# A change to a kernel

A Trainium2 kernel in raw Bass. Each change is traced through the code before it is run; then its result is given, and at the end why.

## The inputs

From the reference program:

~~~python
D_MODEL = 1024
BATCH = 1
SEQ = 256
DEPTH = 1
CTX_LEN = 256
GRID_W = 64
FOURIER_W = 512
FOURIER_GROUPS = 8
RWKV_W = D_MODEL - FOURIER_W
HEAD = 64
N_HEADS = RWKV_W // HEAD
N_DIR = 2
DECAY_RANK = 64
ICLR_RANK = 64
GATE_RANK = 128
D_FF = 2816
RWKV_PROJ_W = 3 * RWKV_W + N_DIR * DECAY_RANK + N_DIR * ICLR_RANK + GATE_RANK
PROJ_W = FOURIER_W + RWKV_PROJ_W
NORM_EPS = 1e-6
GN_EPS = 64e-5
KK_EPS = 1e-12
N_META = 16
Q_BLOCK = 128
EPS = 1e-6
A_HEADS = 8
A_HEAD_DIM = 64
A_QK_WIDTH = A_HEADS * 2 * A_HEAD_DIM
A_V_WIDTH = A_HEADS * 2 * A_HEAD_DIM
B_HEADS = 8
B_KV_HEADS = 2
B_GROUP = B_HEADS // B_KV_HEADS
B_HEAD_DIM = 128
B_Q_WIDTH = B_HEADS * B_HEAD_DIM
B_KV_WIDTH = B_KV_HEADS * B_HEAD_DIM
ROPE_THETA = 10000.0
SPLITS = (A_QK_WIDTH, A_QK_WIDTH, A_V_WIDTH, B_Q_WIDTH, B_KV_WIDTH, B_KV_WIDTH, D_MODEL, D_MODEL)
IN_WIDTH = sum(SPLITS)
N_EXPERTS = 16
EXPERT_FF = 512
CAPACITY_FACTOR = 2
_drawn_inputs = setup_inputs
def setup_inputs(seed=0):
    out = dict(first_inputs(seed))
    for name, value in second_inputs(seed + 1).items():
        if name != "x":
            out[name + "_2"] = value
    return out
def setup_inputs(seed=0):
    import zlib
    import numpy as np
    out = dict(_drawn_inputs(seed))
    spreads = {}
    factors = {'c_ctx': 2.788,
     'decay_w2': 8.0,
     'iclr_a2': 4.795,
     'k_k': 5.703,
     'k_a': 3.854,
     'gn_g': 5.808,
     'gn_b': 6.207,
     'fourier_g': 3.351,
     'ffn_conv_b': 4.426,
     'g_mix_2': 2.984,
     'lambda_q1_2': 8.0,
     'lambda_k1_2': 2.685,
     'g_subln_2': 4.588,
     'g_qnorm_2': 8.0,
     'g_knorm_2': 8.0,
     'g_ffn_2': 3.752}
    for name, (base, spread) in spreads.items():
        noise = np.random.default_rng([zlib.crc32(name.encode()), seed]).standard_normal(out[name].shape)
        drawn = base * np.exp(spread * noise) if base else spread * noise
        out[name] = jnp.asarray(drawn.astype(out[name].dtype))
    for name, factor in factors.items():
        out[name] = (out[name] * factor).astype(out[name].dtype)
    return out
~~~

## The kernel

This version passes the check below. Parts that the changes do not touch are left out, as marked.

~~~python
from contextlib import ExitStack
import math
import numpy as np
import concourse.bass as bass
from concourse import mybir
ALU = mybir.AluOpType
ACT = mybir.ActivationFunctionType
AX = mybir.AxisListType.X
F32 = mybir.dt.float32
P = 128
D = 1024
KD = D // P
TX = 256
TC = 256
TB = TX + TC
FW = 512
RW = 512
HEAD = 64
NJ = RW // P
# ... lines 20 to 25 left out
GN_EPS = 64e-5
# ... lines 27 to 35 left out
NE = 16
# ... lines 37 to 51 left out
def constant_tables():
    t = {}
    i = np.arange(P)
    t["ident"] = np.eye(P)
    t["ones"] = np.ones((P, P))
    t["pick"] = (i[:, None] % 32 == np.arange(2)[None, :]).astype(float)
    t["headones"] = (i[:, None] // 64 == i[None, :] // 64).astype(float)
    t["eye"] = (i[:, None] % 64 == np.arange(64)[None, :]).astype(float)
    row, col = i[:, None] % 64, np.arange(64)[None, :]
    same_8 = row // 8 == col // 8
    for d in range(2):
        strict = (row < col) if d == 0 else (row > col)
        t[f"near{d}"] = -1.0 * (strict & same_8)
        t[f"far{d}"] = -1.0 * (strict & ~same_8)
# ... lines 66 to 71 stand in the diff
    for name, f in (("chan_cos", np.cos), ("chan_sin", np.sin)):
        m = np.zeros((P, P))
        m[:64, :64] = m[64:, 64:] = f(ang)
        t[name] = m
    tt = np.arange(TX)
    ang = 2 * np.pi * (np.outer(tt, tt) % TX) / TX
    scale = 1.0 / math.sqrt(TX * g)
    for k in range(2):
        t[f"tok_cos{k}"] = np.cos(ang)[k * P:(k + 1) * P] * scale
        t[f"tok_sin{k}"] = -np.sin(ang)[k * P:(k + 1) * P] * scale
    rot = np.zeros((P, P))
    half, quarter = 64, 32
    for base in (0, half):
# ... lines 85 to 88 left out
    inv = (np.float32(10000.0) ** (-np.arange(0, half, 2, dtype=np.float32) / np.float32(half))).astype(np.float32)
    n = np.arange(TX)
    row = np.concatenate([np.zeros(META), n // GRID]).astype(np.float32)
    col = np.concatenate([np.zeros(META), n % GRID]).astype(np.float32)
# ... lines 93 to 100 left out
    for k, (q0, nq) in enumerate(QC):
        m = np.zeros((P, L))
# ... lines 103 to 106 left out
def placed(names_and_widths):
    at, out = 0, {}
    for n, w in names_and_widths:
        out[n] = (at, w)
        at += w
    return out, at
# ... lines 113 to 116 left out
PARAM_SIZES = [("ada_b", 48), ("norm1_g", 8), ("norm2_g", 8), ("conv", 36), ("w0", 8), ("a0", 8), ("k_k", 4),
               ("k_a", 4), ("r_k", 4), ("gn_g", 4), ("gn_b", 4), ("fourier_g", 4), ("ffn_conv", 9 * 44),
# ... lines 119 to 126 left out
class Places:
    def __init__(self, tensor, start, end):
        self.tensor, self.at, self.end = tensor, start, end
    def take(self, *shape):
        n = int(np.prod(shape))
        v = self.tensor[:, self.at:self.at + n]
        self.at += n
        assert self.at <= self.end, (self.at, self.end)
        if len(shape) == 2:
            return v.rearrange("p (a b) -> p a b", a=shape[0])
        if len(shape) == 3:
            return v.rearrange("p (a b c) -> p a b c", a=shape[0], b=shape[1])
        if len(shape) == 4:
            return v.rearrange("p (a b c d) -> p a b c d", a=shape[0], b=shape[1], c=shape[2])
        return v
class Tally:
# ... lines 143 to 147 left out
    def wait(self, engine):
        engine.wait_ge(self.sem, self.n)
class Unit:
    def __init__(self, diff, head, tile, first_map, out_head):
        self.diff, self.head, self.tile = diff, head, tile
# ... lines 153 to 162 left out
def two_blocks(nc, dram, out):
    with ExitStack() as ctx:
        mem = ctx.enter_context(nc.sbuf_tensor("mem", [P, (nc.sbuf_usable_end - nc.sbuf_base) // 64 * 16 - 16], F32))
        ps = ctx.enter_context(nc.psum_tensor("ps", [P, 8, 512], F32))
        sems = {}
        def S(name):
            if name not in sems:
                sems[name] = ctx.enter_context(nc.semaphore(name))
            return sems[name]
        def bank(b):
            return ps[:, b, :]
        total = mem.shape[1]
        whole = Places(mem, 0, total)
        ring_at = whole.at
        ring = [whole.take(WBLK) for _ in range(RING)]
        consts = whole.take(NCONST)
        whole.at = max(whole.at, RING * WBLK + CONST["headones"][0] + 3 * D + EFF)
# ... lines 180 to 188 left out
        tokens = whole.take(KD, TB)
        xres = tokens[:, :, TC:TB]
        arena = whole.at
        def cst(name):
            a, n = CONST[name]
            return consts[:, a:a + n]
        def prm(name, i=0, n=1):
            return params[:, PARAM[name] + i:PARAM[name] + i + n]
        ident = cst("ident")
        m1 = Places(mem, arena, total)
        h = m1.take(KD, TB)
        squares = m1.take(KD, TB)
        r = m1.take(NJ, TX)
        k = m1.take(NJ, TB)
        v = m1.take(NJ, TB)
        kk = m1.take(NJ, TB)
        four = m1.take(NJ, TX)
        cum = m1.take(2, NJ, TB)
        wd = m1.take(TB)
        ad = m1.take(TB)
        gd = m1.take(TX)
        y = m1.take(2, NJ, TX)
        root = m1.take(TB)
        rstd = m1.take(TB)
        gate_w = m1.take(RW)
        late_ada = m1.take(KD, PIECE)
        at_h = Places(mem, arena, total)
        spectrum = at_h.take(2, NJ, 2 * P)
        squares_f = at_h.take(NJ, TX)
        at_h.at = arena + KD * TB
        iclr = at_h.take(2, NJ, TB)
        at_cum = Places(mem, 16384 + arena, total)
        assert at_cum.at == arena + 2 * KD * TB + NJ * TX + 3 * NJ * TB + NJ * TX
        mod_rows = at_cum.take(2, 512)
        at_y = Places(mem, at_cum.at - 2 * 512 + 2 * NJ * TB + 2 * TB + TX, total)
# ... lines 224 to 227 left out
        ms = Places(mem, ring_at, ring_at + RING * WBLK)
# ... lines 229 to 232 left out
        assert ms.at == ring_at + WBLK
# ... lines 234 to 239 left out
        ms.at = ring_at + 3 * WBLK
        KW, KT = both(NJ, 2, C), both(NJ, 2, C)
        ZT, X, U = both(NJ, C), both(NJ, C), both(NJ, C)
        late_rows = ms.take(2, PIECE)
        VT = [tokens[:, i, 0:TC].rearrange("p (j c) -> p j c", j=NJ) for i in range(TB // C)]
        ST = [[x[:, d * TC:(d + 1) * TC].rearrange("p (j c) -> p j c", j=NJ) for d in range(2)] for x in (root, rstd)]
        SF = [wd[:, d * TC:(d + 1) * TC].rearrange("p (j c) -> p j c", j=NJ) for d in range(2)]
        root_f, rstd_f = wd[:, 0:TX], wd[:, TX:TB]
        fade = [[ad[:, 4 * (2 * i + d):4 * (2 * i + d) + NJ] for d in range(2)] for i in range(2)]
        mp = Places(mem, arena + 16384, total)
        rw = mp.take(NJ, TX)
# ... lines 251 to 256 stand in the diff
        g = mf.take(NG, TX)
        acc = mf.take(2, TX)
        sq_gained = mf.take(KD, TX)
        sq_meta = mf.take(KD, META)
        m2 = Places(mem, arena, total)
        H = m2.take(KD, L)
        u = m2.take(KD, L)
        late = m2.take(NCONST2)
# ... lines 265 to 269 left out
        lam4 = Places(mem, m2.at - 2 * L, total).take(4, 64)
        expert_at = m2.at
# ... lines 272 to 283 left out
        mx = Places(mem, arena - KD * TB, arena)
# ... lines 285 to 292 left out
        at_consts = Places(mem, RING * WBLK + CONST["headones"][0],
                           RING * WBLK + CONST["headones"][0] + 3 * D + EFF)
        utok = at_consts.take(3, D)
        hidT = at_consts.take(EFF // P, P)
        at_late = Places(mem, arena + 2 * KD * L, arena + 2 * KD * L + CONST2["slot"][0])
        hid = at_late.take(EFF)
        mt = Places(mem, arena + 2 * KD * L, arena + 2 * KD * L + CONST2["slot"][0])
        aff_e, left, above, equal, places = (mt.take(L) for _ in range(5))
        selT = u.rearrange("p k t -> p (k t)").rearrange("p (i t) -> p i t", i=NE // 2)
        me = Places(mem, expert_at, total)
# ... lines 303 to 306 left out
        sg = Places(mem, arena - KD * TB, arena)
# ... lines 308 to 316 left out
        at_selA = Places(mem, arena - KD * TB, arena - KD * TB + 3 * NE * SLOTS)
# ... lines 318 to 331 left out
        use = {b: S("ring%d" % (b % RING)) for b in range(RING)}
# ... lines 333 to 374 left out
        STEPS = TB // C
# ... lines 376 to 382 left out
        def free_bank(engine, name, n, banks=4):
# ... lines 384 to 397 left out
        def _(sp):
# ... lines 399 to 401 left out
            first = CONST["headones"][0]
# ... lines 403 to 435 left out
        def _(pe):
            mm = nc.tensor.matmul
# ... lines 438 to 510 left out
            def turn_values():
# ... lines 512 to 514 left out
                for q in range(4):
                    for i in (2 * q, 2 * q + 1):
                        for j in range(NJ):
                            for hp in (slice(0, 64), slice(64, 128)):
                                at = (i % 2) * NJ * C + j * C
# ... lines 520 to 552 left out
            def turn_piece(i, piece):
                pe.wait_ge(S("mod_rows_kept"), 2 * i + (W_IN + piece + 1))
                for c in range(2):
                    at = 256 + 4 * piece + 2 * c
                    last = mm(bank(7)[:, at:at + 2], late_rows[:, piece, c * P:(c + 1) * P], cst("pick"),
# ... lines 558 to 562 left out
            def heads(out, *terms):
                for j in range(NJ):
                    for i, (lhs, rhs) in enumerate(terms):
                        for hp in (slice(0, 64), slice(64, 128)):
                            last = mm(out[hp, j], lhs[hp, j], rhs[hp, j], start=i == 0, stop=i == len(terms) - 1)
# ... lines 568 to 622 left out
            def inverse_of_far(s):
                for d in range(2):
# ... lines 625 to 628 left out
                    for j in range(NJ):
                        for a in range(2):
                            for hp in (slice(0, 64), slice(64, 128)):
                                last = mm(o[hp, j, a, :], KW[d][hp, j, a, :], ident[hp, hp], start=True, stop=True)
# ... lines 633 to 672 left out
            dense_product("proj", None, None,
                          wait_rhs=lambda kc: pe.wait_ge(S("h_ready"), 2 * (kc + 1)),
                          width=lambda j: ((TB, lambda kc: h[:, kc, :]) if PROJ[j][0] in WIDE
                                           else (TX, lambda kc: h[:, kc, TC:TB])),
# ... lines 677 to 721 left out
            for j in range(NJ):
                pe.wait_ge(S("bonus_terms"), j + 1)
                mm(bank(j // 2)[:, (j % 2) * TX:(j % 2 + 1) * TX], cst("headones"), t4[:, j, :],
                   start=True, stop=True).then_inc(S("bonus_sums"), 1)
            pe.wait_ge(S("y_sum"), 1)
            for j in range(NJ):
                mm(bank(2 + j // 2)[:, (j % 2) * TX:(j % 2 + 1) * TX], cst("headones"), y[:, 0, j, :],
                   start=True, stop=True).then_inc(S("mean_sums"), 1)
            pe.wait_ge(S("lora_in"), 64)
            for j in range(NJ):
                mm(bank(4 + j // 2)[:, (j % 2) * TX:(j % 2 + 1) * TX], gate_w[:, j * P:(j + 1) * P], gd,
# ... lines 733 to 740 stand in the diff
                          after=lambda j: norm_sum("norm2", sq2, j - 1, KD, TX, 7) if j >= 1 else None)
            norm_sum("norm2", sq2, KD - 1, KD, TX, 7)
            pe.wait_ge(S("wout_taken"), KD)
            dense_product("up", lambda kc: h2[:, kc, :], TX,
                          wait_rhs=lambda kc: pe.wait_ge(S("h2_ready"), kc + 1),
                          wait_bank=lambda e, j: e.wait_ge(S("ffn_taps"), 8 * (j + 1)))
            def meta_sums():
                pe.wait_ge(S("norm_squares"), META_SQUARES)
                pe.wait_ge(S("down_taken"), 2)
                for c in range(KD):
                    mm(bank(5)[:, 0:META], cst("ones"), sq_meta[:, c, :], start=c == 0, stop=c == KD - 1)
            def final_sums(c):
                pe.wait_ge(S("norm_squares"), FINAL_SQUARES + 2 * c + 2)
                one = mm(bank(4)[:, 0:TX], cst("ones"), sq2[:, c, :], start=c == 0, stop=c == KD - 1)
                two = mm(bank(5)[:, META:L], cst("ones"), sq_gained[:, c, :], start=c == 0, stop=c == KD - 1)
# ... lines 756 to 758 left out
            for half in range(2):
                if half == 1:
                    pe.wait_ge(S("ffn_taps"), 8 * 2 * NG)
                for q in range(3):
                    b = W_DOWN + 3 * half + q
                    have_block(pe, b)
                    for c in range(4):
                        for kc in range(block_rows(b)):
                            if half == 0 and c == 0:
                                pe.wait_ge(S("ffn_mul"), 8 * q + kc + 1)
                            last = mm(bank(4 * (1 - half) + c)[:, 0:TX], block_view(b)[:, kc, c * P:(c + 1) * P],
# ... lines 770 to 775 left out
                        if half == 1 and q == 2 and c >= 1:
                            final_sums(3 + c)
                    if half == 1 and q == 0:
# ... lines 779 to 781 left out
                    if half == 1 and q == 1:
# ... lines 783 to 785 left out
            def rotate_heads(j):
                e = j - QK_NORM
                if 0 <= e < 10:
# ... lines 789 to 791 left out
                    mm(bank(4)[:, 0:L], cst("ones"), sqq[e % 2], start=True, stop=True).then_inc(S("head_sums"), 1)
                e -= 3
                if 0 <= e < 10:
# ... lines 795 to 800 left out
                    mm(bank(5 + e % 2)[:, 0:L], cst2("rotate"), src, start=True, stop=True).then_inc(S("qk_turned"), 1)
                e = j - V_TURN
                if 0 <= e < 10:
# ... lines 804 to 807 left out
                    for t, (t0, nt) in enumerate(QC):
                        last = nc.tensor.transpose(bank(7)[0:nt, t * P:(t + 1) * P], src[:, t0:t0 + nt], ident)
# ... lines 810 to 813 left out
            def gate_chunk(j):
# ... lines 815 to 822 left out
                for kc in range(KD):
                    last = mm(bank(gate_bank(j))[:, 0:L], w[:, kc, c * P:(c + 1) * P], u[:, kc, :], start=kc == 0, stop=kc == KD - 1)
                last.then_inc(S("proj2"), 1)
            def scores(n):
# ... lines 827 to 834 left out
                for m in range(2):
                    if un.diff:
                        a, b = qa[64 * m:64 * m + 64, un.head, q0:q0 + nq], ka[64 * m:64 * m + 64, un.head, :]
                    else:
                        a, b = qb[:, un.head + m, q0:q0 + nq], kb[:, un.head // 4, :]
                    last = mm(bank(2 * (n % 2) + m)[0:nq, 0:L], a, b, start=True, stop=True)
                last.then_inc(S("scores"), 1)
            def turn_weights(n):
                un = units[n]
                q0, nq = QC[un.tile]
                for m in range(un.maps):
# ... lines 846 to 851 left out
                    for t, (t0, nt) in enumerate(QC):
                        last = nc.tensor.transpose(bank(4 + w % 2)[0:nt, t * P:t * P + nq], ee[n % 3][0:nq, m, t0:t0 + nt],
                                                   ident[0:nq, 0:nq])
                    last.then_inc(S("weights_turned"), 1)
            def weigh_values(n):
                un = units[n]
                for m in range(un.maps):
# ... lines 859 to 866 left out
                    e = un.head if un.diff else 8 + un.head // 4
                    for t, (t0, nt) in enumerate(QC):
                        last = mm(bank(attended_bank(hd))[:, 0:L], V[0:nt, t, e, :], WT[hd % 2][0:nt, t, :], start=t == 0,
# ... lines 870 to 880 left out
            def head_sum(e):
# ... lines 882 to 884 left out
                mm(bank(4)[:, 0:L], cst("ones"), sqq[e % 2], start=True, stop=True).then_inc(S("head_sums"), 1)
# ... lines 886 to 898 left out
            for t, (t0, nt) in enumerate(QC):
                for kc in range(KD):
                    last = mm(bank(0)[0:nt, t * NE:(t + 1) * NE], u[:, kc, t0:t0 + nt], router[:, kc, :],
                              start=kc == 0, stop=kc == KD - 1)
            last.then_inc(routed("logits")[0], 1)
            for c in range(KD):
                if c >= 2:
                    pe.wait_ge(S("utok_kept"), c - 1)
                for t, (t0, nt) in enumerate(QC):
                    last = nc.tensor.transpose(bank(1 + c % 2)[0:nt, t * P:(t + 1) * P], u[:, c, t0:t0 + nt], ident)
                last.then_inc(routed("u_turned")[0], 1)
            pe.wait_ge(S("aff"), 1)
            for t, (t0, nt) in enumerate(QC):
                last = nc.tensor.transpose(bank(3)[0:NE, t0:t0 + nt], aff[0:nt, t, :], ident[0:nt, 0:nt])
            last.then_inc(routed("aff_turned")[0], 1)
            pe.wait_ge(S("places"), 1)
            for t, (t0, nt) in enumerate(QC):
                last = nc.tensor.transpose(bank(4)[0:nt, t * NE:(t + 1) * NE], places[0:NE, t0:t0 + nt],
                                           ident[0:NE, 0:NE])
# ... lines 918 to 964 left out
            for i in range(NE // 2):
# ... lines 966 to 976 left out
                for f in range(4):
                    last = nc.tensor.transpose(bank(2)[:, f * P:(f + 1) * P], hid[:, f * P:(f + 1) * P], ident)
# ... lines 979 to 983 left out
                for half in range(2):
                    for f in range(4):
                        for e in range(2):
                            last = mm(bank(3 + half)[64 * e:64 * e + 64, :], hidT[:, f, 64 * e:64 * e + 64],
                                      w[e][:, f, half * 512:(half + 1) * 512], start=f == 0, stop=f == 3)
# ... lines 989 to 992 left out
        def bc(ap, *shape):
            return ap.to_broadcast(list(shape))
        def per_channel(cols, n, width):
            return bc(cols.rearrange("p (n o) -> p n o", o=1), P, n, width)
        def four_chunks(b):
            return ps[:, b:b + 2, :].rearrange("p b (q t) -> p (b q) t", q=2)
        @block.scalar
        def _(act):
            A = nc.scalar.activation
            act.dma_start(params, dram["params"]).then_inc(S("params_in"), 16)
            def norm(name, src, sq, chunks, n, b, rt, eps, wait=None, width=D):
                for c in range(chunks):
                    if wait:
                        wait(c)
                    A(sq[:, c, 0:n], src[:, c, 0:n], ACT.Square).then_inc(S("norm_squares"), 1)
                act.wait_ge(S("norm_sums"), NORMS[name][0] + 1)
                A(rt[:, 0:n], bank(b)[:, 0:n], ACT.Sqrt, scale=1.0 / width, bias=eps).then_inc(S("norm_roots"), 1)
# ... lines 1010 to 1013 left out
            norm("norm1", tokens, squares, KD, TB, 7, root, EPS)
# ... lines 1015 to 1019 left out
            for c in range(KD):
                for half in range(2):
                    act.wait_ge(S("h_scaled"), 2 * c + half + 1)
                    x = h[:, c, half * TC:(half + 1) * TC]
                    A(x, x, ACT.Identity, bias=mod[:, c, 1 - half:2 - half]).then_inc(S("h_ready"), 1)
            def decays(s):
                for d in range(2):
# ... lines 1027 to 1030 left out
                    A(EC[d], cum[:, d, :, t:t + C], ACT.Exp, scale=-LOG_DECAY)
                    A(EI[d], cum[:, d, :, t:t + C], ACT.Exp, scale=LOG_DECAY).then_inc(turns_of("decays"), 1)
            def keep(s, name, b, dst, *waits, width=C, scale=1.0):
                for d in range(2):
# ... lines 1035 to 1037 left out
                    A(dst[d], by_pair(b(s, d), width), ACT.Copy, scale=scale).then_inc(turns_of(name + "_kept"), 1)
# ... lines 1039 to 1049 left out
            def keep_lora(n):
                for m in (2 * n, 2 * n + 1):
# ... lines 1052 to 1054 left out
                    A(dst[:, d, j, :], bank(4 + d), ACT.Sigmoid, bias=prm(base, NJ * d + j))\
# ... lines 1056 to 1063 left out
            def root_keys(n):
                for j in (n, n + 1):
                    act.wait_ge(S("kk_sums"), j + 1)
                    A(kk_root[:, j, :], bank(6 + j % 2), ACT.Sqrt, bias=KK_EPS).then_inc(S("kk_root"), 1)
# ... lines 1068 to 1072 left out
            for j, (name, i) in enumerate(PROJ):
# ... lines 1074 to 1083 left out
                else:
                    dst, q, n = {"r": (r, 0, TX), "k": (k, 4, TB), "v": (v, 8, TB)}[name]
                    A(dst[:, i, :], b[:, 0:n], ACT.Copy, scale=prm("conv", 12 + q + i)).then_inc(S("conv_mid"), 1)
# ... lines 1087 to 1121 left out
            for i in range(1, STEPS + 1):
# ... lines 1123 to 1128 left out
                if i == 1:
                    act.wait_ge(S("norm_sums"), NORMS["four"][0] + 1)
                    A(root_f, bank(6)[:, 0:TX], ACT.Sqrt, scale=1.0 / FW, bias=EPS).then_inc(S("norm_roots"), 1)
# ... lines 1132 to 1134 left out
                keep(i - 1, "removed", chain, U, scale=-1.0)
# ... lines 1136 to 1143 left out
                    keep(i, "M", first, B3)
                keep_piece(i - 1, 1)
                if i < STEPS:
                    keep(i, "M2", first, B1)
                    keep(i, "M4", first, B3)
                    keep_keys(i)
                act.wait_ge(S("mod_turned"), 2 * (i - 1) + (W_IN + 2))
                A(mod[:, 4 * i + 12:4 * i + 16, :], bank(7)[:, 256:264].rearrange("p (n o) -> p n o", o=2), ACT.Copy)\
                    .then_inc(S("mod_kept"), 1)
# ... lines 1153 to 1162 stand in the diff
                A(h2[:, c, :], h2[:, c, :], ACT.Identity, bias=mod[:, 24 + c, 0:1]).then_inc(S("h2_ready"), 1)
            def activate_gate(j):
                act.wait_ge(S("ffn_taps"), 8 * (j + 1))
                A(g[:, j, :], g[:, j, :], ACT.Silu).then_inc(S("ffn_act"), 1)
            for j in range(2 * NG):
                act.wait_ge(S("up"), j + 1)
                if j >= NG + 2:
                    act.wait_ge(S("ffn_mul"), j - NG - 1)
                dst = g[:, j, :] if j < NG else acc[:, j % 2, :]
                A(dst, bank(j % 4)[:, 0:TX], ACT.Identity, scale=prm("ffn_conv", 4 * 2 * NG + j),
                  bias=prm("ffn_b", j)).then_inc(S("ffn_mid"), 1)
# ... lines 1174 to 1177 left out
            for c in range(KD):
                act.wait_ge(S("down_taken"), c + 1)
                A(sq2[:, c, :], xres[:, c, :], ACT.Square).then_inc(S("norm_squares"), 1)
                A(sq_gained[:, c, :], xres[:, c, :], ACT.Square, scale=prm("final_g", c)).then_inc(S("norm_squares"), 1)
            act.wait_ge(S("mean_mixed"), 1)
            A(rt2[:, 0:META], mean2[:, 0:META], ACT.Sqrt, scale=1.0 / D, bias=EPS)
            A(rt2[:, META:L], mean2[:, META:L], ACT.Sqrt, scale=1.0 / D, bias=EPS * EPS).then_inc(S("norm_roots"), 1)
            A(root[:, 0:TX], bank(4)[:, 0:TX], ACT.Sqrt, scale=1.0 / D, bias=EPS).then_inc(S("norm_roots"), 1)
            def head_square(name, e, head):
                if e >= 2:
                    act.wait_ge(S("head_sums"), HEAD_NORMS[name] + e - 1)
                A(sqq[e % 2], head, ACT.Square).then_inc(S("head_squares"), 1)
            def head_root(name, e, width=P):
# ... lines 1191 to 1193 left out
                A(rt2, bank(4)[:, 0:L], ACT.Sqrt, scale=1.0 / width, bias=EPS).then_inc(S("head_roots"), 1)
# ... lines 1195 to 1208 left out
            def exponentials(n):
# ... lines 1210 to 1215 left out
                scale = HEAD ** -0.5 if un.diff else P ** -0.5
                for m in range(2):
                    src = sc[n % 2][0:nq, m, :] if un.diff else bank(2 * (n % 2) + m)[0:nq, 0:L]
                    last = A(ee[n % 3][0:nq, m, :], src, ACT.Exp, scale=scale, bias=stat[n % 3][0:nq, 2 + m:3 + m],
# ... lines 1220 to 1262 left out
            norm("gffn", H, sqq8, KD, L, 7, rt2, EPS, wait=lambda c: act.wait_ge(S("wout2_taken"), c + 1))
# ... lines 1264 to 1273 left out
            def keep_gathered(q, half):
                for g in range(2):
                    n = 4 * q + 2 * half + g
                    act.wait_ge(S("gathered"), n + 1)
                    c = 4 * half + 2 * g
# ... lines 1279 to 1283 left out
            for i in range(NE // 2):
# ... lines 1285 to 1297 left out
                for half in range(2):
                    act.wait_ge(S("down_e"), 2 * i + half + 1)
                    A(yexp[:, half * 512:(half + 1) * 512], bank(3 + half), ACT.Copy).then_inc(S("y_e"), 1)
            norm("last", H[:, :, META:L], sqq8, KD, TX, 0, rt2, EPS,
                 wait=lambda c: act.wait_ge(S("added"), 4 * (NE // 2 - 1) + c // 2 + 1))
        @block.vector
        def _(dve):
            V_ = nc.vector
            tt, stt, ts = V_.tensor_tensor, V_.scalar_tensor_tensor, V_.tensor_scalar
            def apply_norm(name, src, dst, n, rt, rs, gain, done, chunks=KD):
                dve.wait_ge(*norm_root(name))
                V_.reciprocal(rs[:, 0:n], rt[:, 0:n]).then_inc(S("norm_recips"), 1)
                dve.wait_ge(S("norm_recips"), NORMS[name][0] + 1)
                for c in range(chunks):
                    stt(out=dst[:, c, :], in0=src[:, c, :], scalar=gain(c), in1=rs[:, 0:n], op0=ALU.mult,
                        op1=ALU.mult).then_inc(S(done), 1)
            V_.memset(cond_act, 0.0).then_inc(S("cond_cleared"), 1)
            dve.wait_ge(S("params_in"), 16)
            tt(gain12, prm("final_g", 0, KD), prm("g_mix", 0, KD), ALU.mult)
            ts(ka_rest, prm("k_a", 0, NJ), -1.0, 1.0, ALU.mult, ALU.add)
            ts(ka_rest2, prm("k_a", 0, NJ), -2.0, 2.0, ALU.mult, ALU.add).then_inc(S("ka_rest"), 1)
            dve.wait_ge(*norm_root("norm1"))
            V_.reciprocal(rstd, root).then_inc(S("norm_recips"), 1)
            dve.wait_ge(S("mod_turned"), W_IN)
            tt(mod[:, 0:16, :], bank(2)[:, 0:32].rearrange("p (n o) -> p n o", o=2), per_channel(prm("ada_b", 0, 16), 16, 2),
               ALU.add).then_inc(S("mod_kept"), 1)
            dve.wait_ge(S("mod_kept"), 1)
            stt(out=coef1, in0=mod[:, 8:16, :], scalar=1.0, in1=per_channel(prm("norm1_g", 0, KD), KD, 2),
# ... lines 1326 to 1328 left out
            for c in range(KD):
                for half in range(2):
                    t = slice(half * TC, (half + 1) * TC)
                    stt(out=h[:, c, t], in0=tokens[:, c, t], scalar=coef1[:, c, 1 - half:2 - half], in1=rstd[:, t],
                        op0=ALU.mult, op1=ALU.mult).then_inc(S("h_scaled"), 1)
            def conv(n):
                name, i = PROJ[3 + n]
                dst, at, n_seq = {"r": (r, 0, 1), "k": (k, 4, 2), "v": (v, 8, 2)}[name]
                q = at + i
# ... lines 1338 to 1340 left out
                stt(out=dst[:, :, 1:TX], in0=src[:, :, 0:TX - 1], scalar=prm("conv", q), in1=dst[:, :, 1:TX],
                    op0=ALU.mult, op1=ALU.add).then_inc(S("conv_steps"), 1)
                dve.wait_ge(S("conv_steps"), 2 * n + 1)
                stt(out=dst[:, :, 0:TX - 1], in0=src[:, :, 1:TX], scalar=prm("conv", 24 + q), in1=dst[:, :, 0:TX - 1],
                    op0=ALU.mult, op1=ALU.add).then_inc(S("conv_steps"), 1)
            def scaled_key(j):
                conv(j)
                dve.wait_ge(S("conv_steps"), 2 * j + 2)
                ts(kk[:, j, :], k[:, j, :], prm("k_k", j), None, ALU.mult).then_inc(S("kk_scaled"), 1)
            def unit_key(j):
# ... lines 1351 to 1353 left out
                V_.reciprocal(rstd, kk_root[:, j, :]).then_inc(S("kk_recip"), 1)
                dve.wait_ge(S("kk_recip"), j + 1)
                tt(kk[:, j, :], kk[:, j, :], rstd, ALU.mult).then_inc(S("kk_unit"), 1)
            def decay_sums(d):
                dve.wait_ge(S("lora_taken"), 7 + d)
                for j in range(NJ):
                    x, keep = cum[:, d, j, :], cst("keep%d" % d)
                    if d == 1:
                        x, keep = x[:, ::-1], keep[:, ::-1]
                    last = V_.tensor_tensor_scan(x, keep, x, 0.0, ALU.mult, ALU.add)
                last.then_inc(S("sums"), 1)
            def masked(dst, src, name, width):
                return tt(dst, src, bc(cst(name)[:, 0:width].rearrange("p (o c) -> p o c", o=1), P, NJ, width), ALU.mult)
# ... lines 1367 to 1378 left out
            def keep(s, name, b, dst):
                for d in range(2):
                    dve.wait_ge(*turn(name, s, d))
                    V_.tensor_copy(dst[d], by_pair(prep_bank(s, d, b), C)).then_inc(turns_of(name + "_kept"), 1)
# ... lines 1383 to 1386 left out
            def keep_removals(s):
                for d in range(2):
# ... lines 1389 to 1391 left out
                    else:
                        both_parts = by_pair(prep_bank(s, d, 1), 2 * C)
                        masked(B1[d], both_parts[:, :, 0:C], "near%d" % d, C).then_inc(turns_of("AT_kept"), 1)
                        tt(GU[s % 2][d], both_parts[:, :, C:2 * C],
                           bc(cst("gram%d" % d)[:, C:2 * C].rearrange("p (o c) -> p o c", o=1), P, NJ, C), ALU.mult)
# ... lines 1397 to 1405 left out
            def keep_state(s):
                for d in range(2):
                    dve.wait_ge(*turn("state_made", s, d))
                    if s == 0:
                        V_.tensor_copy(ST[1][d], by_pair(4 + d, C)).then_inc(turns_of("state_kept"), 1)
# ... lines 1411 to 1427 left out
            V_.memset(EX[0][:, :, 0:1], 1.0).then_inc(S("edges"), 1)
            V_.memset(EX[1][:, :, C:C + 1], 1.0).then_inc(S("edges"), 1)
# ... lines 1430 to 1433 left out
            for i in range(STEPS):
# ... lines 1435 to 1446 left out
                if i == 1:
                    apply_norm("four", four, four, TX, root_f, rstd_f, lambda c: prm("fourier_g", c), "four_norm", NJ)
# ... lines 1449 to 1456 left out
            own = Tally(S("vector_steps"))
            n = own
            n(tt(t4, iclr[:, 0, :, TC:TB], iclr[:, 1, :, TC:TB], ALU.add))
            n.wait(dve)
            for j in range(NJ):
                n(ts(t4[:, j, :], t4[:, j, :], prm("k_a", j), ka_rest2[:, j:j + 1], ALU.mult, ALU.add))
            n.wait(dve)
            n(tt(t4, t4, k[:, :, TC:TB], ALU.mult))
            n.wait(dve)
            for j in range(NJ):
                stt(out=t4[:, j, :], in0=t4[:, j, :], scalar=prm("r_k", j), in1=r[:, j, :], op0=ALU.mult, op1=ALU.mult)\
# ... lines 1468 to 1473 stand in the diff
            dve.wait_ge(S("coefs"), 2)
            stt(out=coef2, in0=mod[:, 32:40, 0], scalar=1.0, in1=prm("norm2_g", 0, KD), op0=ALU.add,
                op1=ALU.mult).then_inc(S("coefs"), 1)
            dve.wait_ge(S("mean_sums"), NJ)
            dve.wait_ge(S("y_sum"), 1)
            for j in range(NJ):
                stt(out=y[:, 0, j, :], in0=four_chunks(2)[:, j, :], scalar=-1.0 / HEAD, in1=y[:, 0, j, :], op0=ALU.mult,
                    op1=ALU.add).then_inc(S("y_centred"), 1)
            dve.wait_ge(S("bonus_sums"), NJ)
            n(tt(bonus, four_chunks(0), v[:, :, TC:TB], ALU.mult))
# ... lines 1484 to 1496 stand in the diff
            dve.wait_ge(S("gates"), NJ)
            for j in range(NJ):
                tt(rw[:, j, :], four_chunks(4)[:, j, :], y[:, 0, j, :], ALU.mult).then_inc(S("rw_ready"), 1)
            for c in range(KD):
                dve.wait_ge(S("wout"), c + 1)
                stt(out=xres[:, c, :], in0=bank(c % 4)[:, 0:TX], scalar=mod[:, 16 + c, 0:1], in1=xres[:, c, :],
                    op0=ALU.mult, op1=ALU.add).then_inc(S("wout_taken"), 1)
            apply_norm("norm2", xres, h2, TX, root, rstd, lambda c: coef2[:, c:c + 1], "h2_scaled")
            n = Tally(S("ffn_taps"))
            for j in range(2 * NG):
# ... lines 1507 to 1509 left out
                for tap in range(9):
# ... lines 1511 to 1516 left out
                    if tap > 0:
                        n.wait(dve)
                    n(stt(out=o, in0=src[:, r0 + dy:r1 + dy, c0 + dx:c1 + dx],
                          scalar=prm("ffn_conv", tap * 2 * NG + j), in1=o, op0=ALU.mult, op1=ALU.add))
            for c in range(KD):
                half, q = c // 4, c % 4
                if q < 3:
                    dve.wait_ge(S("down"), 3 * half + q + 1)
                else:
                    dve.wait_ge(S("down_read"), 3 * half + 3)
                stt(out=xres[:, c, :], in0=bank(4 * (1 - half) + q)[:, 0:TX], scalar=mod[:, 40 + c, 0:1], in1=xres[:, c, :],
                    op0=ALU.mult, op1=ALU.add).then_inc(S("down_taken"), 1)
            dve.wait_ge(S("norm_sums"), NORMS["final1"][0] + 1)
            own(V_.tensor_copy(mean2, bank(5)[:, 0:L]))
            own.wait(dve)
            stt(out=mean2[:, META:L], in0=bank(4)[:, 0:TX], scalar=EPS, in1=mean2[:, META:L], op0=ALU.mult,
                op1=ALU.add).then_inc(S("mean_mixed"), 1)
            dve.wait_ge(*norm_root("gmix"))
            V_.reciprocal(rs2, rt2).then_inc(S("norm_recips"), 1)
            dve.wait_ge(S("norm_recips"), NORMS["gmix"][0] + 1)
            for c in range(KD):
                stt(out=u[:, c, 0:META], in0=H[:, c, 0:META], scalar=prm("g_mix", c), in1=rs2[:, 0:META], op0=ALU.mult,
                    op1=ALU.mult).then_inc(S("gmix_norm"), 1)
                stt(out=u[:, c, META:L], in0=xres[:, c, :], scalar=gain12[:, c:c + 1], in1=rs2[:, META:L], op0=ALU.mult,
                    op1=ALU.mult).then_inc(S("gmix_norm"), 1)
            apply_norm("final1", xres, H[:, :, META:L], TX, root, rstd, lambda c: prm("final_g", c), "H_ready")
            n = Tally(S("lam_sums"))
            dve.wait_ge(S("block2_in"), 48)
            for q in range(2):
                n(V_.tensor_tensor_reduce(lam4[:, 2 * q, :], lam4[:, 2 * q, :], lam4[:, 2 * q + 1, :], 1.0, 0.0,
                                          ALU.mult, ALU.add, lam_s[:, q:q + 1]))
            ts(sub_gain, prm("subln"), 1.0 - LAM_INIT, None, ALU.mult).then_inc(S("sub_gain"), 1)
            def qk(e):
                return qb[:, e, :] if e < 8 else kb[:, e - 8, :]
            def normed_head(name, e, head, gain):
# ... lines 1552 to 1554 left out
                V_.reciprocal(rs2, rt2).then_inc(S("head_recips"), 1)
                dve.wait_ge(S("head_recips"), HEAD_NORMS[name] + e + 1)
                stt(out=head, in0=head, scalar=gain, in1=rs2, op0=ALU.mult, op1=ALU.mult)\
                    .then_inc(S(name + "_normed"), 1)
            for i in range(13):
                if i < 10:
                    normed_head("qk", i, qk(i), prm("qnorm") if i < 8 else prm("knorm"))
# ... lines 1562 to 1572 left out
            for e in range(10):
                dve.wait_ge(S("V_turned"), e + 1)
                V_.tensor_copy(V[:, 0:2, e, :], bank(7)[:, 0:2 * P].rearrange("p (t c) -> p t c", t=2))
                V_.tensor_copy(V[0:16, 2, e, :], bank(7)[0:16, 2 * P:3 * P]).then_inc(S("V_kept"), 1)
# ... lines 1577 to 1579 left out
            n.wait(dve)
            n(tt(lam_s[:, 5:6], lam_s[:, 3:4], lam_s[:, 4:5], ALU.add))
            n.wait(dve)
# ... lines 1583 to 1585 left out
            def maxima_and_weights(n):
                un, old = (units[n] if n < len(units) else None), (units[n - 2] if n >= 2 else None)
                if un:
# ... lines 1589 to 1592 left out
                    if un.diff:
                        slope = 2.0 ** (-8.0 * (un.head + 1) / AH)
# ... lines 1595 to 1597 left out
                        biased(stt(out=sc[n % 2][0:nq, :, :], in0=dist, scalar=-slope * HEAD ** 0.5, in1=both,
                                   op0=ALU.mult, op1=ALU.add))
                        both = sc[n % 2][0:nq, :, :]
                if old:
# ... lines 1602 to 1604 left out
                    weighed(V_.reciprocal(so[0:oq, 6:8], so[0:oq, 4:6]))
                if un:
                    if un.diff:
                        biased.wait(dve)
                    maxed(V_.tensor_reduce(st[0:nq, 0:2], both, AX, ALU.max))
                if old:
                    weighed.wait(dve)
# ... lines 1612 to 1618 left out
                if un:
                    maxed.wait(dve)
                    ts(st[0:nq, 2:4], st[0:nq, 0:2], -(HEAD ** -0.5 if un.diff else P ** -0.5), None, ALU.mult)\
                        .then_inc(S("maxima"), 1)
                if old and old.diff:
                    weighed.wait(dve)
                    stt(out=e[0:oq, 0, :], in0=e[0:oq, 1, :], scalar=so[0:oq, 7:8], in1=e[0:oq, 0, :], op0=ALU.mult,
# ... lines 1626 to 1635 left out
            for j in range(KD):
# ... lines 1637 to 1639 left out
                n.wait(dve)
# ... lines 1641 to 1646 left out
            apply_norm("gffn", H, u, L, rt2, rs2, lambda c: prm("g_ffn", c), "gffn_norm")
# ... lines 1648 to 1650 left out
            for rows, t0, t1 in parts:
                n(V_.tensor_reduce(rstat[0:rows, t0:t1], bank(0)[0:rows, t0 * NE:t1 * NE]
                                   .rearrange("p (t e) -> p t e", e=NE), AX, ALU.max))
            n.wait(dve)
# ... lines 1655 to 1659 left out
            for rows, t0, t1 in parts:
                n(V_.tensor_reduce(rstat[0:rows, 3 + t0:3 + t1], aff[0:rows, t0:t1, :], AX, ALU.add))
            n.wait(dve)
            for rows, t0, t1 in parts:
                n(V_.reciprocal(rstat[0:rows, 3 + t0:3 + t1], rstat[0:rows, 3 + t0:3 + t1]))
            n.wait(dve)
# ... lines 1666 to 1672 left out
            n(V_.tensor_copy(aff_e[e16, :], bank(3)[e16, 0:L]))
            n.wait(dve)
            src = aff_e
            for _ in range((CAP - 1) // 8):
                n(V_.max(top8[e16, :], src[e16, :]))
                n.wait(dve)
                n(V_.match_replace(left[e16, :], top8[e16, :], src[e16, :], -1.0))
                n.wait(dve)
                src = left
            n(V_.max(top8[e16, :], left[e16, :]))
            n.wait(dve)
# ... lines 1684 to 1686 left out
            n.wait(dve)
            n(V_.tensor_reduce(counts[e16, 0:1], above[e16, :], AX, ALU.add))
            n(V_.tensor_tensor_scan(left[e16, :], equal[e16, :], equal[e16, :], 0.0, ALU.add, ALU.max))
            n.wait(dve)
            n(ts(counts[e16, 1:2], counts[e16, 0:1], -1.0, float(CAP), ALU.mult, ALU.add))
            n.wait(dve)
            n(stt(out=equal[e16, :], in0=left[e16, :], scalar=counts[e16, 1:2], in1=equal[e16, :], op0=ALU.is_le,
                  op1=ALU.mult))
            n.wait(dve)
            n(tt(above[e16, :], above[e16, :], equal[e16, :], ALU.add))
            n.wait(dve)
            n(V_.tensor_tensor_scan(left[e16, :], above[e16, :], above[e16, :], 0.0, ALU.add, ALU.max))
            n.wait(dve)
# ... lines 1700 to 1704 left out
            n.wait(dve)
# ... lines 1706 to 1736 left out
        def _(pool):
# ... lines 1738 to 1744 left out
            def stage_keys(s):
                for d in range(2):
# ... lines 1747 to 1752 left out
                    n.wait(pool)
                    n(tt(keys[:, :, 0, :], keys[:, :, 0, :], per_channel(ka_rest, NJ, C), ALU.add))
                    n.wait(pool)
                    n(tt(keys[:, :, 0, :], keys[:, :, 0, :], k[:, :, t:t + C], ALU.mult))
                    n.wait(pool)
# ... lines 1758 to 1884 left out
~~~

## The check

Each version is built for the chip and then run in the instruction-level simulator with its race detector on. The run must end, and the outputs must be finite and agree with the reference within bounds. A version can fail by a data race, a semaphore race, a deadlock, NaN or inf, wrong values, a read of memory that it has not written, or a refusal by the build. The simulator fills memory that was never written with NaN and refuses most reads of bytes that still belong to an earlier tile. The race detector takes semaphore waits and drains, with what follows from them, as order. Queue order serves between TensorE's matmuls and transposes, except in the row-tile case below; on another engine it does not order a compute instruction's write after an earlier compute instruction's read, whatever the distance. It also counts as data races, when nothing orders them, two engines on one PSUM bank and 32-partition quadrant, reads included; two matmuls from different row tiles of one tiling mode into one bank and quadrant; and two Pool instructions in which different Q7 cores both read or both write the same 16 partitions, the cores being counted from each operand's start partition. A wait on an engine's compute instruction covers its earlier compute instructions. Most reads of SBUF or PSUM bytes last written under another tensor's name are refused, padding included.

## Change 1, to the kernel above

~~~diff
--- before.py
+++ after.py
@@ -66,6 +66,9 @@
         t[f"gram{d}"] = np.concatenate([strict, strict | (row == col)], axis=1).astype(float)
         tok = np.arange(TB) % C
         t[f"keep{d}"] = np.tile((tok != (0 if d == 0 else C - 1)).astype(float), (P, 1))
+    head = np.zeros((P, 30))
+    head[:64, 14] = head[64:, 15] = 1.0
+    t["head_rows"] = head
     g = FW // 8
     cc = np.arange(g)
     ang = 2 * np.pi * np.outer(cc, cc) / g
@@ -251,6 +254,7 @@
         bonus = mp.take(NJ, TX)
         ysq = mp.take(NJ, TX)
         t4 = mp.take(NJ, TX)
+        one_head = Places(mem, arena + 2 * NJ * TX, arena + KD * TB).take(16, 64)[0:16]
         mf = Places(mem, arena, total)
         h2 = mf.take(KD, TX)
         sq2 = mf.take(KD, TX)
@@ -733,8 +737,20 @@
                    start=True, stop=True).then_inc(S("gates"), 1)
             for j in range(NJ):
                 pe.wait_ge(S("y_squares"), j + 1)
-                mm(bank(6 + j // 2)[:, (j % 2) * TX:(j % 2 + 1) * TX], cst("headones"), ysq[:, j, :],
-                   start=True, stop=True).then_inc(S("var_sums"), 1)
+                for half in range(2):
+                    m = NJ * half + j
+                    last = mm(bank(6)[0:16, 0:P], cst("head_rows")[:, 14 - 2 * m:30 - 2 * m],
+                              ysq[:, j, half * P:(half + 1) * P], start=m == 0, stop=m == 2 * NJ - 1)
+            last.then_inc(S("var_sums"), 1)
+            pe.wait_ge(S("y_sum"), 3)
+            pe.wait_ge(S("y_centred"), NJ)
+            for j in range(NJ):
+                for half in range(2):
+                    m, at = NJ * half + j, (j % 2) * TX + half * P
+                    last = mm(bank(2 + j // 2)[:, at:at + P],
+                              one_head[:, 2 * m:2 * m + 2, :].rearrange("p a c -> p (a c)"),
+                              y[0:16, 1, 1, 0:P], start=True, stop=True)
+                last.then_inc(S("var_sums"), 1)
             pe.wait_ge(S("y_scaled"), NJ)
             dense_product("wout", lambda kc: four[:, kc, :] if kc < NJ else rw[:, kc - NJ, :], TX,
                           wait_rhs=lambda kc: pe.wait_ge(S("rw_ready"), kc - NJ + 1) if kc >= NJ else None,
@@ -1153,10 +1169,8 @@
             for j in range(NJ):
                 act.wait_ge(S("y_centred"), j + 1)
                 A(ysq[:, j, :], y[:, 0, j, :], ACT.Square).then_inc(S("y_squares"), 1)
-            for j in range(NJ):
-                act.wait_ge(S("var_sums"), j // 2 * 2 + 2)
-                A(y[:, 1, j, :], four_chunks(6)[:, j, :], ACT.Sqrt, scale=1.0 / HEAD, bias=GN_EPS)\
-                    .then_inc(S("var_root"), 1)
+            act.wait_ge(S("var_sums"), 1)
+            A(y[0:16, 1, 0, 0:P], bank(6)[0:16, 0:P], ACT.Sqrt, scale=1.0 / HEAD, bias=GN_EPS).then_inc(S("var_root"), 1)
             norm("norm2", xres, sq2, KD, TX, 7, root, EPS, wait=lambda c: act.wait_ge(S("wout_taken"), c + 1))
             for c in range(KD):
                 act.wait_ge(S("h2_scaled"), c + 1)
@@ -1468,6 +1482,8 @@
                     .then_inc(S("bonus_terms"), 1)
             dve.wait_ge(S("y_kept"), 8)
             tt(y[:, 0, :, :], y[:, 0, :, :], y[:, 1, :, :], ALU.add).then_inc(S("y_sum"), 1)
+            V_.tensor_copy(one_head, ident[0:16, 0:16].rearrange("p (a o) -> p a o", o=1).to_broadcast([16, 16, 64]))\
+                .then_inc(S("y_sum"), 1)
             dve.wait_ge(S("mod_kept"), 9)
             tt(mod[:, 16:48, :], mod[:, 16:48, :], per_channel(prm("ada_b", 16, 32), 32, 2), ALU.add)\
                 .then_inc(S("coefs"), 1)
@@ -1484,13 +1500,13 @@
             n.wait(dve)
             for j in range(NJ):
                 n(ts(bonus[:, j, :], bonus[:, j, :], prm("gn_b", j), None, ALU.add))
+            dve.wait_ge(S("var_root"), 1)
+            V_.reciprocal(y[0:16, 1, 1, 0:P], y[0:16, 1, 0, 0:P]).then_inc(S("y_sum"), 1)
+            n.wait(dve)
             for j in range(NJ):
-                dve.wait_ge(S("var_root"), j + 1)
-                n(V_.reciprocal(y[:, 1, j, :], y[:, 1, j, :]))
-            for j in range(NJ):
-                dve.wait_ge(S("vector_steps"), n.n - NJ + j + 1)
-                stt(out=y[:, 0, j, :], in0=y[:, 0, j, :], scalar=prm("gn_g", j), in1=y[:, 1, j, :], op0=ALU.mult,
-                    op1=ALU.mult).then_inc(S("y_scaled"), 1)
+                dve.wait_ge(S("var_sums"), j // 2 * 2 + 3)
+                stt(out=y[:, 0, j, :], in0=y[:, 0, j, :], scalar=prm("gn_g", j), in1=four_chunks(2)[:, j, :],
+                    op0=ALU.mult, op1=ALU.mult).then_inc(S("y_scaled"), 1)
             dve.wait_ge(S("y_scaled"), NJ)
             n(tt(y[:, 0, :, :], y[:, 0, :, :], bonus, ALU.add))
             n.wait(dve)
~~~

### Trace

1. Hunks in order.
 - The tables gain `head_rows`, [128, 30].
 - `one_head` is a new view, [16, 16, 64], at `arena + 2*NJ*TX`.
 - PE: variance sums go to `bank(6)[0:16, 0:P]` with a single `var_sums` increment. Then come waits on `y_sum` 3 and `y_centred` NJ, and eight K=16 matmuls into banks 2 and 3 with four more increments.
 - ACT: four square roots become one, on [16, 128], into `y[0:16, 1, 0, 0:P]`; `var_root` now reaches 1.
 - DVE: a `tensor_copy` fills `one_head` (`y_sum` 2).
 - DVE: one reciprocal into `y[0:16, 1, 1, 0:P]` (`y_sum` 3) replaces four, and the scaling reads `four_chunks(2)` after `var_sums` waits.

2. `head_rows`. `head[:64, 14] = head[64:, 15] = 1.0`, sliced `14 - 2*m : 30 - 2*m`. For m=0 the slice is 14:30, for m=3 it is 8:24, for m=7 it is 0:16. The ones land in columns 2m and 2m+1 each time, always 16 columns inside 30. The table stands after `headones`, so it lies in the part that `at_consts` overwrites in block 2, long after this use. The lines that place tables into `CONST` and load them are left out; nothing printed excludes the name.

3. Does the table push the arena? `whole.at = max(whole.at, ... + CONST["headones"][0] + 3 * D + EFF)` reserves 3072+512 = 3584 words from `headones`, taking EFF as 512 from the inputs. The tables from there to the last `tok_sin` take 128 + 64 + 2·(64+64+128+512) + 256 + 1024 = 3008 words, so 3038 with the addition, if the later tables are in the second constant set. The max absorbs 30 words; at worst growth is 120 bytes per partition.

4. `one_head` bytes. The start is arena+2048 and 16·64 = 1024 words follow, to arena+3072, below the end at arena+4096. `spectrum` is 2·4·256 = 2048 words, ending exactly there. `squares_f` occupies exactly the same 1024 words, and `h` lay there before. All are views of `mem`, so no foreign tensor name arises.
 Could PE still be reading `squares_f` when DVE writes `one_head`? ACT waits `norm_sums` for "four" before its root, and DVE's `apply_norm("four", ...)` waits that root at i == 1, so the PE reads and ACT writes precede. The projections' reads of `h` are earlier on PE.
 The next owner is `sq2`, arena+2048 to 4096. ACT writes it after `wout_taken`, which DVE raises after `wout`, and PE issues `wout` after the matmuls that read `one_head`. That wait covers them.

5. Copy into `one_head`. Source `ident[0:16, 0:16]` broadcast to [16, 16, 64] matches the destination, giving `one_head[p, a, :] = (p == a)`. Both are SBUF starting at partition 0. The load of `ident` reaches DVE through PE's earlier transposes with `ident`, whose results feed the recurrence before `y_kept` 8.

6. First PE loop. The order is j=0: m=0, 4; j=1: m=1, 5; j=2: m=2, 6; j=3: m=3, 7. `start=m == 0` is the first issued and `stop` at m=7 is the last issued. One group accumulates over the same 16 partitions and 128 columns; each matmul adds its two rows and zeros elsewhere. The Trainium skill's PSUM page says a matmul without the first flag adds where the bit is set, which m=0 set for all these columns. Row 2m+a is head a of chunk j, time half `half`. The rhs `ysq[:, j, half*P:...]` is covered by `y_squares` j+1.
 Bank 6 was already written under the same wait by the old lines, over a larger footprint; the new one lies inside it. Bank 7 is no longer touched here. Its later use by norm2 follows the `y_squares` waits on ACT, whose `mod_kept` copy out of bank 7 is earlier.

7. ACT root. `act.wait_ge(S("var_sums"), 1)`: can another increment reach 1 first? Every printed increment of `var_sums` is PE's, and the first follows the whole group. The target `y[:, 1, 0]` was read by DVE's `y_sum` add. DVE raised `y_centred` after `dve.wait_ge(S("y_sum"), 1)`, and ACT waited `y_centred` 4, so the write follows the read. Shapes are [16, 128] on both sides, and the input is a full sum over 64 squares, with scale 1/64 still correct.

8. Reciprocal. `dve.wait_ge(S("var_root"), 1)` orders it after the root. Its target row `y[:, 1, 1]` was last read by DVE's own add, already waited through `y_sum` 1. It raises `y_sum` to 3: add 1, copy 2, reciprocal 3, all on DVE. The earlier waits for 1 are met by the add; VectorE's queue is described as strict FIFO and a completion there covers earlier ones. No other engine increments `y_sum` in the printed lines.

9. Expansion matmuls. PE waits `y_sum` 3, which covers `one_head` and the reciprocal, and `y_centred` 4, which covers DVE's reads of the means in banks 2 and 3. lhsT `one_head[:, 2m:2m+2, :]` is [16, 128], rhs is [16, 128], output is [128, 128]: out[c, t] = rstd[2m + c//64, t].
 Addresses: j=0 at columns 0 and 128 of bank 2; j=1 at 256 and 384; j=2 and j=3 likewise in bank 3. m=4·half+j agrees with step 6 at both ends: j=3, half=1 gives m=7, columns 384 to 512 of bank 3. Each group is a single matmul with start and stop, so clearing the bank's bits loses no data.
 A row-tile conflict? All eight start at row 0 with K=16. The earlier K=128 means are separated by the `y_centred` wait, and the later `wout` by `y_scaled`.

10. DVE scaling. `var_sums` is 1 after step 6, then 2, 3, 4, 5. Waits: j=0,1 need 3, so bank 2 is complete; j=2,3 need 5, so bank 3 is complete. DVE thus reads bank 2 while PE writes only bank 3. Operands: `in0` SBUF, `in1` PSUM, a single PSUM tensor input. The old order against `y_centred` writes and ACT's Square reads of `y[:, 0]` went through `var_root`; the new wait on `var_root` 1 comes after all four Squares on ACT. PE's mean reads were closed by `mean_sums` NJ.

11. Removed waits. The per-j `vector_steps` wait protected the old reciprocals, which are gone. `n.wait(dve)` after the bias adds still covers `bonus` before `tt(y, y, bonus)`. `var_root` is waited for only at 1 in the printed code.

12. Cycle check and banks 0-3. PE group, ACT root, DVE reciprocal, PE expansion, DVE scaling, PE `wout`: each waits only on an earlier link. DVE waits for `gates` only after this, and PE issued those before the variance loop. Does `wout` overwrite bank 2 or 3 too soon? `pe.wait_ge(S("y_scaled"), NJ)` stands before it and counts all four PSUM reads.

13. Weighing. No finding survives. The riskiest new access is DVE's read of banks 2 and 3 between PE's expansion and PE's `wout`; `dve.wait_ge(S("var_sums"), j // 2 * 2 + 3)` and `pe.wait_ge(S("y_scaled"), NJ)` close it. The remaining doubt is in the left-out table placement and possible unseen users of arena+2048. The forecast is that it passes.

Verdict before the run: it passes the check (chance of passing: 88 in 100).

### Result

The version passed the check. It also gave the right result on a Trainium2 chip.

## Why change 1 passed

A near version failed with a data race:

~~~text
PsumBankConflict: PSUM bank conflict (core 0): DVE READ(ps) and the earlier PE WRITE(ps) both use PSUM bank 2, partitions 0-31, and nothing orders them: the earlier instruction is PE instruction #3592 and engine DVE is only synchronized with PE instructions through #3590.
Prior Instruction I-4433 :  PE Matmult out=[dt.float32@ps_set+1408:[[4096, 128], [1, 128]]] in=[dt.float32@mem_set+48385:[[53200, 16], [1, 128]], dt.float32@mem_set+28033:[[53200, 16], [1, 128]]] start_tensor_calc=True stop_tensor_calc=True tile_size=(32, 128) tile_position=(0, 0)  update:S[var_sums]++1
[cut]
~~~

From that version to this one:

~~~diff
--- before.py
+++ after.py
@@ -1505,5 +1505,5 @@
             n.wait(dve)
             for j in range(NJ):
-                dve.wait_ge(S("var_sums"), j + 2)
+                dve.wait_ge(S("var_sums"), j // 2 * 2 + 3)
                 stt(out=y[:, 0, j, :], in0=y[:, 0, j, :], scalar=prm("gn_g", j), in1=four_chunks(2)[:, j, :],
                     op0=ALU.mult, op1=ALU.mult).then_inc(S("y_scaled"), 1)
~~~

The place most easily broken is DVE's scaling read of `four_chunks(2)`. Chunks 0 and 1 share bank 2, chunks 2 and 3 share bank 3. PE raises `var_sums` to 1 after the variance group, then to 2, 3, 4 and 5 after the pairs for j=0 to 3. The line `dve.wait_ge(S("var_sums"), j // 2 * 2 + 3)` asks for 3 at j=0 and 1, and 5 at j=2 and 3, so each bank is fully written before DVE touches it.

The near version waited for `j + 2`. At j=0 that is 2, reached by the second matmul of chunk 0, which is #3590. The blamed #3592 writes at `ps_set+1408`; bank 2 starts at 2·512 = 1024, so this is column 384: chunk 1, half 1, carrying the increment to 3. DVE reads columns 0 to 255. The columns are disjoint, but the bank and quadrant are the same, which the message reports and the PSUM page of the Trainium skill calls a collision.

The other end, `wout` reusing banks 2 and 3, is held by `pe.wait_ge(S("y_scaled"), NJ)`.

The final version passed the simulator and, separately, the chip. The near version is not reported as run on the chip.

The trace in hindsight. The forecast was right. Step 10 decided it: semaphore values 1 to 5 against waits of 3, 3, 5, 5, ending with "DVE thus reads bank 2 while PE writes only bank 3". Step 13 then named that same read as the riskiest access, and the near version fails exactly there. The recounts hold: 3008 words and 3038 with the new table, within 3584; 1024 words of `one_head` at arena+2048; slices 14:30, 8:24, 0:16.

Steps 2, 3 and 4 leaned on left-out lines for table placement and for other users of arena+2048; the pass settles those doubts for this build.

To carry over. When a change makes VectorE read PSUM chunks that TensorE has just written, count the wait to the last TensorE write into the whole bank and quadrant, not to the chunk's own write, since disjoint columns of one bank still collide.
